# A change to a kernel

A Trainium2 kernel in raw Bass. Each change is traced through the code before it is run; then its result is given, and at the end why.

## The inputs

From the reference program:

~~~python
D_MODEL = 1024
BATCH = 1
SEQ = 256
DEPTH = 1
DEC_BATCH = 8
DEC_SEQ = 1
PAST_LEN = 2048
PAGE_SIZE = 128
MIX_W = D_MODEL
CONV_W = MIX_W // 2
CONV_GROUPS = 4
CONV_K = 3
RET_W = MIX_W // 2
RET_HEADS = 4
RET_HD = RET_W // RET_HEADS
RET_CHUNK = 128
ROPE_BASE = 10000.0
PROJ_W = 3 * CONV_W + 4 * RET_W
N_EXPERTS = 32
TOP_K = 4
D_FF = D_MODEL
SWIGLU_LIMIT = 7.0
SWIGLU_ALPHA = 1.702
EXPERT_BLOCK = 128
RMS_EPS = 1e-6
GN_EPS = 1e-5
kernel_name = "hymba_conv_retention_moe_step"
_drawn_inputs = setup_inputs
def setup_inputs(seed: int = 0) -> dict:
    key = jax.random.key(seed)
    ks = jax.random.split(key, 20)
    f32 = jnp.float32
    nrm = lambda k, s, sc: jax.random.normal(k, s, f32) * sc
    return {
        "x_prompt": nrm(ks[0], (BATCH, SEQ, D_MODEL), 1.0),
        "x_sample": nrm(ks[1], (DEC_BATCH, DEC_SEQ, D_MODEL), 1.0),
        "state_conv": nrm(ks[2], (DEPTH, DEC_BATCH, CONV_K - 1, CONV_W), 1.0),
        "state_ret": nrm(ks[3], (DEPTH, DEC_BATCH, RET_HEADS, RET_HD, RET_HD), 0.5),
        "norm_mix": 1.0 + nrm(ks[4], (DEPTH, D_MODEL), 0.02),
        "w_in": nrm(ks[5], (DEPTH, D_MODEL, PROJ_W), D_MODEL ** -0.5),
        "conv_w": nrm(ks[6], (DEPTH, CONV_K, CONV_W), CONV_K ** -0.5),
        "ret_norm": 1.0 + nrm(ks[7], (DEPTH, RET_W), 0.02),
        "w_out": nrm(ks[8], (DEPTH, MIX_W, D_MODEL), MIX_W ** -0.5),
        "norm_ffn": 1.0 + nrm(ks[9], (DEPTH, D_MODEL), 0.02),
        "w_router": nrm(ks[10], (DEPTH, D_MODEL, N_EXPERTS), D_MODEL ** -0.5),
        "b_router": nrm(ks[11], (DEPTH, N_EXPERTS), 0.01),
        "w_up": nrm(ks[12], (DEPTH, N_EXPERTS, D_MODEL, 2 * D_FF), D_MODEL ** -0.5),
        "b_up": nrm(ks[13], (DEPTH, N_EXPERTS, 2 * D_FF), 0.01),
        "w_down": nrm(ks[14], (DEPTH, N_EXPERTS, D_FF, D_MODEL), D_FF ** -0.5),
        "b_down": nrm(ks[15], (DEPTH, N_EXPERTS, D_MODEL), 0.01),
        "norm_final": 1.0 + nrm(ks[16], (D_MODEL,), 0.02),
    }
def setup_inputs(seed=0):
    import zlib
    import numpy as np
    out = dict(_drawn_inputs(seed))
    spreads = {}
    factors = {'ret_norm': 4.154, 'b_router': 2.799, 'b_up': 8.0, 'b_down': 22.117, 'norm_final': 8.176}
    for name, (base, spread) in spreads.items():
        noise = np.random.default_rng([zlib.crc32(name.encode()), seed]).standard_normal(out[name].shape)
        drawn = base * np.exp(spread * noise) if base else spread * noise
        out[name] = __import__('jax').numpy.asarray(drawn.astype(out[name].dtype))
    for name, factor in factors.items():
        out[name] = (out[name] * factor).astype(out[name].dtype)
    return out
~~~

## The kernel

This version passes the check below. Parts that the changes do not touch are left out, as marked.

~~~python
from contextlib import ExitStack
import concourse.bass as bass
from concourse import mybir
F32 = mybir.dt.float32
BF16 = mybir.dt.bfloat16
I32 = mybir.dt.int32
U32 = mybir.dt.uint32
ALU = mybir.AluOpType
ACT = mybir.ActivationFunctionType
AX = mybir.AxisListType
P = 128
D = 1024
SEQ = 256
NS = 8
T = SEQ + NS
CT = 3
CONV_W = 512
HEADS = 4
HD = 128
CHUNK = 128
PROJ = 7 * 512
E = 32
TOP = 4
FF = 1024
KT = D // P
CAP = 64
# ... lines 27 to 29 left out
RMS_EPS = 1e-6
GN_EPS = 1e-5
W = 256
UC = 4
DC = 2
CPR = UC + DC
FIRST = CPR
RING = 9
TOK = [(0, 128), (128, 128), (256, NS)]
XC, GB, GC, Q, K, V, G = range(7)
ORDER = [K, Q, V, GC, XC, G, GB]
def hybrid_layer(nc, x_prompt, x_sample, state_conv, state_ret, norm_mix, w_in, conv_w, ret_norm, w_out,
# ... lines 42 to 47 left out
    with ExitStack() as top:
        def make(ctx):
            def sb(name, shape, dt=F32):
                return ctx.enter_context(nc.sbuf_tensor(name, shape, dt))
            return sb
        def sem(name):
            return top.enter_context(nc.semaphore(name))
        sb = make(top)
        ring_a = sb("ring_a", [P, FIRST, 4 * FF])
        ring_b = sb("ring_b", [P, RING - FIRST, 4 * FF])
        ident = sb("ident", [P, P])
        slots = sb("slots", [P, P])
        minus_half = sb("minus_half", [P, 1])
        x_tok = sb("x_tok", [P, CT, D])
        h_tok = sb("h_tok", [P, CT, D])
        vec = sb("vec", [P, 104])
        pick = sb("pick", [P, CT, CAP])
        pick_b = sb("pick_b", [P, CT, CAP], BF16)
        xn_s = sb("xn_s", [P, D], BF16)
        rankm = sb("rankm", [P, CT, E])
        gates = sb("gates", [P, CT, E])
        bias_up = sb("bias_up", [P, E, 2, KT])
        counts = sb("counts", [P, E], I32)
        most = sb("most", [P, 1], I32)
        bank = top.enter_context(nc.psum_tensor("bank", [P, 8, 512], F32))
# ... lines 73 to 76 left out
        landed = [sem(f"landed{s}") for s in range(RING)]
        slots_in = sem("slots_in")
        pick_ready = sem("pick_ready")
        out_done = sem("out_done")
        stream = [("u", 0, j) for j in range(UC)]
# ... lines 82 to 85 left out
        def chunk_src(chunk):
            kind, e, j = chunk
            return w_up_v[e, j] if kind == "u" else w_down_v[e, j]
        def last_src(p, c):
            return w_down[0, E - 1, c * 4 * P:(c + 1) * 4 * P, p * 512:(p + 1) * 512].rearrange("(p k) n -> p k n", k=4)
        with ExitStack() as ph:
            sb = make(ph)
            carved = [0, 0]
            def carve(pair, *shape):
                size = int(np.prod(shape))
                view = ring_b[:, pair, carved[pair]:carved[pair] + size]
                carved[pair] += size
                if len(shape) == 2:
# ... lines 99 to 123 stand in the diff
            sample32 = h_tok[0:HEADS * NS, 0, 0:3 * HD].rearrange("p (a d) -> p a d", a=3)
            k_part = h_tok[:, 1, 0:32]
            q_part = h_tok[:, 1, 32:64]
            v_part = h_tok[:, 1, 64:64 + HD]
            o_part = h_tok[:, 1, 192:192 + HD]
            scores = h_tok[:, 2, :].rearrange("p (c h n) -> p c h n", c=2, h=HEADS)
            q_xi = h_tok[:, 0, 512:1024].rearrange("p (h n) -> p h n", h=HEADS)
# ... lines 131 to 140 stand in the diff
            ident_in = sem("ident_in")
            rows_in = sem("rows_in")
            misc_in = sem("misc_in")
            state_in = sem("state_in")
            win = [sem(f"win{s}") for s in range(2)]
            v_chain = sem("v_chain")
            a_chain = sem("a_chain")
            g_chain = sem("g_chain")
# ... lines 149 to 154 left out
            proj_psum = sem("proj_psum")
# ... lines 156 to 174 left out
            mean_psum = sem("mean_psum")
            dev_ready = sem("dev_ready")
            var_psum = sem("var_psum")
            std_ready = sem("std_ready")
            mix_ready = sem("mix_ready")
# ... lines 180 to 189 stand in the diff
            exp_ready = sem("exp_ready")
            mask_ready = sem("mask_ready")
            rank_psum = sem("rank_psum")
            bu_in = sem("bu_in")
            bu_psum = sem("bu_psum")
            bu_ready = sem("bu_ready")
            x_zero = sem("x_zero")
            xn_zero = sem("xn_zero")
            xn_ready = sem("xn_ready")
            xc_used = sem("xc_used")
# ... lines 200 to 212 stand in the diff
            idxf = rt[:, 228:228 + CT * TOP].rearrange("p (c k) -> p c k", c=CT)
            gsum = rt[:, 252:252 + CT]
            mask = rt[:, 256:256 + CT * E].rearrange("p (c e) -> p c e", c=CT)
            ONEH = CT * TOP * E
            onehot = qr[:, :, :].rearrange("p h n -> p (h n)")[:, 0:ONEH].rearrange("p (c k e) -> p c k e", c=CT, k=TOP)
# ... lines 218 to 234 stand in the diff
                sp.wait_ge(snew, 1)
                sp.dma_start(ret_sample[0].rearrange("b h (x d) e -> (b h x) d e", x=4), state).then_inc(state_out, 16)
                sp.wait_ge(ncv_rows, 1)
                sp.dma_start(conv_prompt[0, 0], nc_rows[0:2, :]).then_inc(out_done, 16)
                sp.dma_start(conv_sample[0, :, 1, :], nc_rows[2:2 + NS, :]).then_inc(out_done, 16)
            @block.sync
            def _(sp):
                sp.dma_start(x_tok[:, 0, :], x_prompt[0, 0:P]).then_inc(x_in[0], 16)
                sp.dma_start(ident[:], c_square[:, 0, :]).then_inc(ident_in, 16)
                sp.dma_start(x_tok[:, 1, :], x_prompt[0, P:SEQ]).then_inc(x_in[1], 16)
                sp.wait_ge(x_zero, 1)
                sp.dma_start(x_tok[0:NS, 2, :], x_sample.rearrange("b s d -> (b s) d")).then_inc(x_in[2], 16)
                sp.dma_start(rows[0:8, :], norm_mix.rearrange("a (k p) -> (a k) p", p=P)).then_inc(rows_in, 16)
                sp.dma_start(rows[8:12, :], ret_norm.rearrange("a (k p) -> (a k) p", p=P)).then_inc(rows_in, 16)
                sp.dma_start(rows[12:24, :], conv_w[0].rearrange("j (m p) -> (j m) p", p=P)).then_inc(rows_in, 16)
                sp.dma_start(rows[24:88, :], state_conv[0].rearrange("b j (m p) -> (b j m) p", p=P)).then_inc(rows_in, 16)
                sp.dma_start(rows[88:96, :], norm_ffn.rearrange("a (k p) -> (a k) p", p=P)).then_inc(rows_in, 16)
                sp.dma_start(g_pairs, norm_ffn[0].rearrange("(c n) -> c n", c=4)).then_inc(rows_in, 16)
                sp.dma_start(square[:], c_square[:, 1:8, :]).then_inc(const_in, 16)
                sp.dma_start(rope[:], c_rope).then_inc(const_in, 16)
                sp.dma_start(xi[:], c_xi[:, 0:HEADS, :]).then_inc(const_in, 16)
                sp.dma_start(zeta[:], c_xi[:, HEADS, 0:HEADS]).then_inc(const_in, 16)
                sp.dma_start(route[:], c_route).then_inc(const_in, 16)
                for j in range(2):
                    sp.dma_start(w_ring[:, j], mix_src(j)).then_inc(win[j], 16)
                sp.dma_start(slots[:], c_slots).then_inc(slots_in, 16)
                sp.dma_start(state, state_ret[0].rearrange("b h (x d) e -> (b h x) d e", x=4)).then_inc(state_in, 16)
                sp.dma_start(w_rt[:], w_router[0].rearrange("(k p) e -> p k e", p=P)).then_inc(misc_in, 16)
                sp.dma_start(b_rt[:], b_router.partition_broadcast(P)[:, 0, :]).then_inc(misc_in, 16)
# ... lines 264 to 274 stand in the diff
                            sp.wait_ge(bu_psum, 1)
                        elif j == 13:
                            sp.wait_ge(summed, 5)
                        elif j == 15:
                            store_states(sp)
                        if j % 2 and k < 5:
                            sp.dma_start(ring_a[:, k, :], chunk_src(stream[k])).then_inc(landed[k], 16)
# ... lines 282 to 287 stand in the diff
                pool.memset(x_tok[:, 2, :], 0.0).then_inc(x_zero, 1)
                pool.memset(minus_half[:], -0.5).then_inc(g_chain, 1)
                pool.memset(xn_s[:], 0.0).then_inc(xn_zero, 1)
                chain = [1]
                def root(out, in_, eps, n):
                    chain[0] += 1
                    pool.tensor_scalar(out, in_, eps, None, ALU.add).then_inc(g_chain, 1)
                    pool.wait_ge(g_chain, chain[0])
                    return pool.tensor_tensor(out, out, minus_half[0:n].broadcast_to(list(out.shape)), ALU.pow)
                def scale(summed, at):
                    for c, (t0, n) in enumerate(TOK):
# ... lines 299 to 309 stand in the diff
                    return pe.transpose(out, in_, ident[0:n, 0:n])
                pe.wait_ge(ident_in, 16)
                for k in range(KT):
                    for c, (t0, n) in enumerate(TOK):
                        if k == 0:
                            pe.wait_ge(x_scaled, c + 1)
                        if k == 0 and c == 1:
                            pe.wait_ge(rows_in, 16 * 6)
                            turn(bank[:, 7, 0:96], rows[0:96, :], 96)
                            for pair in range(2):
                                mm = turn(bank[:, 7, 96 + 4 * pair:100 + 4 * pair], g_pairs[:, pair:2 * P - 1 + pair:2], 4)
# ... lines 321 to 325 left out
                def project(j):
                    for m in range(4):
                        i = 4 * j + m
                        slot = i // 2 % 2
# ... lines 330 to 349 left out
                for j in range(2 * FF // P):
                    at = j // 4 * 4 * P + j % 4
# ... lines 352 to 371 left out
                for c in range(2):
                    for h in range(HEADS):
                        at = slice(c * CHUNK, (c + 1) * CHUNK)
# ... lines 375 to 404 left out
                for h in range(HEADS):
                    pe.matmul(bank[:, 4 + h, 0:T], square[:, MEAN, :], tmp[:, h, :],
                              start=True, stop=True).then_inc(mean_psum, 1)
                next(last)
                for h in range(HEADS):
                    pe.wait_ge(dev_ready, h + 1)
                    pe.matmul(bank[:, 4 + h, 0:T], square[:, MEAN, :], vt[:, h, :],
                              start=True, stop=True).then_inc(var_psum, 1)
                next(last)
                pe.wait_ge(std_ready, 1)
                for m in range(4):
                    mm = turn(bank[0:2 + NS, 4, m * P:(m + 1) * P], nc_t[:, m, :], P)
                mm.then_inc(ncv_psum, 1)
# ... lines 418 to 473 stand in the diff
                chain = [0]
                def link(ins):
                    chain[0] += 1
                    ins.then_inc(a_chain, 1)
                    act.wait_ge(a_chain, chain[0])
                for c, (t0, n) in enumerate(TOK):
# ... lines 480 to 482 left out
                    nc.scalar.activation(junk[0:n], x_tok[0:n, c, :].rearrange("p (a b) -> p a b", a=4), ACT.Square,
                                         scale=D ** -0.5, accum_out=small[0:n, c:c + 1]).then_inc(ssq_done, 1)
# ... lines 485 to 487 left out
                nc.scalar.activation(vec[:, 0:96], bank[:, 7, 0:96], ACT.Copy).then_inc(vec_ready, 1)
                act.wait_ge(vec_ready, 1)
                for k in range(KT):
                    act.wait_ge(xnt_psum, k + 1)
                    nc.scalar.activation(xnt[:, k, :], bank[:, k, 0:T], ACT.Copy,
                                         scale=vec[:, k:k + 1]).then_inc(xnt_ready, 1)
# ... lines 494 to 510 left out
                for b, dst in ((0, k_tok), (1, k_tok), (2, v_tok), (3, v_tok)):
                    act.wait_ge(kv_tok_psum, b + 1)
                    for h in range(HEADS):
                        ins = nc.scalar.activation(dst[:, b % 2, h, :], bank[:, 4 + b, h * HD:(h + 1) * HD], ACT.Copy,
                                                   scale=zeta[:, h:h + 1] if b < 2 else 1.0)
# ... lines 516 to 518 left out
                for c in range(2):
                    act.wait_ge(o_psum, c + 1)
                    nc.scalar.activation(tmp[:, :, c * P:(c + 1) * P],
                                         bank[:, 4 + c, :].rearrange("p (h n) -> p h n", h=HEADS),
                                         ACT.Copy).then_inc(o_ready, 1)
                for m in range(4):
                    act.wait_ge(proj_psum, 4 * 5 + m + 1)
                    nc.scalar.activation(sg[:, m, :], bank[:, m, 0:T], ACT.Silu).then_inc(proj_out, 1)
                act.wait_ge(eps_ready, 1)
                for h in range(HEADS):
                    act.wait_ge(var_psum, h + 1)
                    nc.scalar.activation(vt[:, h, :], bank[:, 4 + h, 0:T], ACT.Sqrt,
# ... lines 531 to 568 stand in the diff
                chain = [0]
                def link(ins):
                    chain[0] += 1
                    ins.then_inc(v_chain, 1)
                    dve.wait_ge(v_chain, chain[0])
                tt, ts, stt = nc.vector.tensor_tensor, nc.vector.tensor_scalar, nc.vector.scalar_tensor_tensor
                nc.vector.memset(small[:, 14:15], GN_EPS).then_inc(eps_ready, 1)
                nc.vector.memset(small[:, 6:12], 0.0).then_inc(small_zero, 1)
                for c, (t0, n) in enumerate(TOK):
                    dve.wait_ge(scale_ready, c + 1)
                    ts(h_tok[0:n, c, :], x_tok[0:n, c, :], small[0:n, 3 + c:4 + c], None, ALU.mult).then_inc(x_scaled, 1)
# ... lines 580 to 582 left out
                for k in range(KT):
                    ins = ts(w_rt[:, k, :], w_rt[:, k, :], vec[:, 88 + k:89 + k], None, ALU.mult)
# ... lines 585 to 642 left out
                for h in range(HEADS):
                    ins = stt(out=state1[:, h, :], in0=state1[:, h, :], scalar=float(gammas[h][1]),
# ... lines 645 to 671 left out
                def gate_conv(m):
                    dve.wait_ge(proj_psum, 24 + m + 1)
                    tt(mix_in[:, m, :], mix_in[:, m, :], bank[:, m, 0:T], ALU.mult).then_inc(gated, 1)
                for h in range(HEADS):
                    dve.wait_ge(mean_psum, h + 1)
                    link(tt(tmp[:, h, :], tmp[:, h, :], bank[:, 4 + h, 0:T], ALU.subtract))
                    tt(vt[:, h, :], tmp[:, h, :], tmp[:, h, :], ALU.mult).then_inc(dev_ready, 1)
                gate_conv(0)
                dve.wait_ge(dev_ready, HEADS)
                link(tt(tmp[:, :, :], tmp[:, :, :], sg[:, :, :], ALU.mult))
                gate_conv(1)
                for h in range(HEADS):
                    dve.wait_ge(std_ready, h + 1)
                    link(nc.vector.reciprocal(vt[:, h, :], vt[:, h, :]))
                    tt(mix_in[:, 4 + h, :], tmp[:, h, :], vt[:, h, :], ALU.mult).then_inc(mix_ready, 1)
                    if h == 2:
# ... lines 688 to 738 stand in the diff
                link(nc.vector.tensor_reduce(gates[:], prod.rearrange("p c k e -> p c e k"), AX.X, ALU.add))
        with ExitStack() as ph:
            sb = make(ph)
            xg = sb("xg", [P, 512])
            xs = sb("xs", [P, 2, KT, CAP])
            h_rows = sb("h_rows", [P, FF])
            hb = sb("hb", [P, 2, KT, CAP])
            sig = sb("sig", [P, KT, CAP])
            av = sb("av", [P, KT, CAP])
# ... lines 748 to 752 left out
            b_down_sb = g_fin[0:E, :]
# ... lines 754 to 784 left out
            bd_in = sem("bd_in")
# ... lines 786 to 799 left out
            H, Y, X, HT, C = 0, 2, 3, 4, 6
            YL, CL = (Y, H), (C, HT)
            SUMS = CT * (E + 2)
            LAST = E * CPR
# ... lines 804 to 814 left out
            def each_overflow(eng, greatest, body, at_round=None, after=None):
                k = eng.alloc_register(f"rounds_{eng.engine.name}")
                eng.reg_mov(k, 0)
                with eng.If(greatest > CAP):
                    with eng.Fori(1, OVER) as r:
                        if at_round is not None:
                            at_round(r)
                        with eng.Fori(0, E) as e:
                            count = eng.value_load(counts[0:1, bass.ds(e, 1)], min_val=0, max_val=T)
                            with eng.If(count > r * CAP):
                                body(e, eng.snap(k, min_val=0, max_val=E * OVER))
                                eng.reg_add(k, k, 1)
                    if after is not None:
                        after(eng.snap(k, min_val=0, max_val=E * OVER))
# ... lines 829 to 835 stand in the diff
                        for c in range(2):
                            sp.dma_start(ring(s)[:, c * 2 * FF:(c + 1) * 2 * FF].rearrange("p (k n) -> p k n", k=4),
                                         last_src(s - LAST + 2, c)).then_inc(landed[s % RING] if c == 0 else last_in[s - LAST + 2], 16)
                        continue
                    if s == RING - 1:
# ... lines 841 to 848 stand in the diff
                def overflow(e, k):
                    sp.wait_ge(mm_done, k * CPR + LAST)
                    for j in range(CPR):
                        sp.dma_start(ring(j), w_up_v[e, j] if j < UC else w_down_v[e, j - UC]).then_inc(landed[j], 16)
                each_overflow(sp, greatest_load(sp), overflow)
                for c in range(2):
                    sp.wait_ge(fin_ready, c + 1)
                    sp.wait_ge(fin_rows, c + 1)
                    sp.dma_start(y_prompt[0, c * P:(c + 1) * P, :], h_tok[:, c, :]).then_inc(stored, 16)
                sp.wait_ge(fin_ready, 3)
                sp.wait_ge(fin_rows, 3)
                sp.dma_start(y_sample.rearrange("b s d -> (b s) d"), h_tok[0:NS, 2, :]).then_inc(stored, 16)
# ... lines 861 to 878 left out
            def _(pe):
# ... lines 880 to 899 left out
                def turn_x(n):
                    pe.wait_ge(xg_copied, n + 1)
                    for j in range(4):
                        at = j // 2 * 2 * P + j % 2
# ... lines 904 to 938 left out
                def combine(n, c):
                    t0, m = TOK[c]
# ... lines 941 to 958 left out
                    for half in range(2):
                        at = slice(half * CAP, (half + 1) * CAP)
# ... lines 961 to 969 left out
                def combine_last(p, c):
                    t0, m = TOK[c]
# ... lines 972 to 976 left out
                    for half in range(2):
                        at = slice(half * CAP, (half + 1) * CAP)
# ... lines 979 to 981 left out
                def bias(c):
                    t0, m = TOK[c]
# ... lines 984 to 1083 left out
            def _(act):
# ... lines 1085 to 1117 left out
                def square_part(p, c, done):
                    n = TOK[c][1]
                    nc.scalar.activation(sig[0:n].rearrange("p j s -> p (j s)"), h_tok[0:n, c, p * 512:(p + 1) * 512],
                                         ACT.Square, scale=D ** -0.5,
                                         accum_out=st[0:n, 3 * p + c:3 * p + c + 1]).then_inc(done, 1)
# ... lines 1123 to 1332 left out
    xi = np.zeros((P, HEADS + 1, CHUNK), f)
# ... lines 1334 to 1337 left out
    half = HD // 2
    inv = (f(10000.0) ** (-np.arange(half, dtype=f) / f(half))).astype(f)
    at = np.concatenate([np.arange(SEQ), np.full(NS, 2048)]).astype(f)
# ... lines 1341 to 1345 left out
    route = np.zeros((P, E + CT + 33), f)
# ... lines 1347 to 1351 left out
    slots = np.tile(np.arange(P, dtype=f) % CAP, (P, 1))
# ... lines 1353 to 1358 left out
def build(nc, inputs):
# ... lines 1360 to 1362 left out
    for name, a in [(n, inputs[n]) for n in _INS] + list(consts.items()):
        a = np.ascontiguousarray(a)
        arrays[f"in_{name}"] = a
        args.append(nc.dram_tensor(f"in_{name}", a.shape, mybir.dt.from_np(a.dtype), kind="ExternalInput").ap())
# ... lines 1367 to 1376 left out
~~~

## The check

Each version is built for the chip and then run in the instruction-level simulator with its race detector on. The run must end, and the outputs must be finite and agree with the reference within bounds. A version can fail by a data race, a semaphore race, a deadlock, NaN or inf, wrong values, a read of memory that it has not written, or a refusal by the build. The simulator fills memory that was never written with NaN and refuses most reads of bytes that still belong to an earlier tile.

## Change 1, to the kernel above

~~~diff
--- before.py
+++ after.py
@@ -99,25 +99,26 @@
                     return view.rearrange("p (a b) -> p a b", a=shape[0])
                 return view.rearrange("p (a b c) -> p a b c", a=shape[0], b=shape[1])
             w_ring = ring_b[:, 2, :].rearrange("p (s k w) -> p s k w", s=2, k=KT)
-            xnt = carve(0, KT, T)
             kr = carve(0, HEADS, T)
             rope = carve(0, 2, T)
-            w_rt = carve(0, KT, E)
+            packed = carve(0, 3, NS * HEADS)
+            carved[0] = 2 * FF
+            k_tok = carve(0, 2, HEADS, HD)
+            v_tok = carve(0, 2, HEADS, HD)
             mix_in = carve(1, KT, T)
-            v_tok = carve(1, 2, HEADS, HD)
-            square = carve(1, 7, P)
+            tmp = carve(1, HEADS, T)
+            xi = carve(1, HEADS, CHUNK)
+            w_rt = sb("w_rt", [P, KT, E])
+            xnt = sb("xnt", [P, KT, T])
+            square = sb("square", [P, 7, P])
             qr = sb("qr", [P, HEADS, T])
             vt = sb("vt", [P, HEADS, T])
             sg = sb("sg", [P, HEADS, T])
-            tmp = sb("tmp", [P, HEADS, T])
-            xi = sb("xi", [P, HEADS, CHUNK])
             zeta = sb("zeta", [P, HEADS])
             route = sb("route", [P, E + CT + 33])
             rows = sb("rows", [P, P])
             u_pad = sb("u_pad", [P, HEADS, SEQ + 2])
-            packed = sb("packed", [P, 3, NS * HEADS])
             u_s = sb("u_s", [P, HEADS, NS])
-            k_tok = sb("k_tok", [P, 2, HEADS, HD])
             small = sb("small", [P, 16])
             state = ring_a[:, 5, :].rearrange("p (d e) -> p d e", e=HD)
             outer = ring_a[:, 4, :].rearrange("p (d e) -> p d e", e=HD)
@@ -131,10 +132,14 @@
             state1 = h_tok[:, 1, 512:1024].rearrange("p (h n) -> p h n", h=HEADS)
             g_pairs = k_tok[0:4, 0, 0:2, :].rearrange("p h e -> p (h e)")
             nc_t = sb("nc_t", [P, HEADS, 2 + NS])
-            nc_rows = v_tok[0:2 + NS, 0, :, :].rearrange("p h e -> p (h e)")
+            nc_rows = u_pad[:].rearrange("p h n -> p (h n)")[0:2 + NS, 0:CONV_W]
             b_rt = sb("b_rt", [P, E])
             UPPER, MEAN, ONES, DECAY = 0, 1, 2, 3
-            TOKEN_BANK = ((2, 3, 4), (5, 6, 4))
+            HT0, HTS, COUNT = 5, 4, 0
+            LOGIT, RANK = (7, 7, 0), (1, 1, 4)
+            HT1 = [HT0, HT0, HT0, HT0, 2, 2, 6, 6]
+            wo_slot = [ring_b[:, pair, at:at + 2 * FF].rearrange("p (k w) -> p k w", k=4)
+                       for pair in (0, 2) for at in (0, 2 * FF)]
             decay = square[:, DECAY:DECAY + HEADS, :]
             x_in = [sem(f"x_in{c}") for c in range(CT)]
             const_in = sem("const_in")
@@ -180,10 +185,17 @@
             ncv_ready = sem("ncv_ready")
             ncv_psum = sem("ncv_psum")
             ncv_rows = sem("ncv_rows")
+            wo_in = [sem(f"wo_in{i}") for i in range(4)]
             wo_psum = sem("wo_psum")
-            wo_out = sem("wo_out")
+            ws_psum = sem("ws_psum")
+            hs_copied = sem("hs_copied")
+            hs_in = sem("hs_in")
+            h0_ready = sem("h0_ready")
+            h1_ready = sem("h1_ready")
+            h2_ready = sem("h2_ready")
+            ht_act = sem("ht_act")
+            ht_dve = sem("ht_dve")
             ht_psum1 = sem("ht_psum1")
-            h_ready = sem("h_ready")
             ssq2 = sem("ssq2")
             lg_psum = sem("lg_psum")
             top_ready = sem("top_ready")
@@ -200,13 +212,11 @@
             gated = sem("gated")
             w_rt_ready = sem("w_rt_ready")
             small_zero = sem("small_zero")
-            logits_read = sem("logits_read")
-            lg_copied = sem("lg_copied")
             scale_ready = sem("scale_ready")
             eps_ready = sem("eps_ready")
             state1_out = sem("state1_out")
             state_out = sem("state_out")
-            rt = kr[:, :, :].rearrange("p h n -> p (h n)")
+            rt = qr[:, :, :].rearrange("p h n -> p (h n)")[:, CT * TOP * E:]
             logit = rt[:, 0:CT * E].rearrange("p (c e) -> p c e", c=CT)
             top8 = rt[:, 96:96 + CT * 8].rearrange("p (c e) -> p c e", c=CT)
             gate = rt[:, 216:216 + CT * TOP].rearrange("p (c k) -> p c k", c=CT)
@@ -218,17 +228,22 @@
             prod = vt[:, :, :].rearrange("p h n -> p (h n)")[:, 0:ONEH].rearrange("p (c k e) -> p c k e", c=CT, k=TOP)
             idx8 = sb("idx8", [P, CT, 8], U32)
             b_up_sb = ring_a[0:E, 3, 0:2 * FF]
-            lg_rows = sg[0:E, 0, :]
             junk = u_pad[:, :, 0:256]
+            sg_flat = sg[:].rearrange("p h n -> p (h n)")
+            hs_part = sg_flat[:, 0:2 * P]
+            junk2 = sg_flat[:, 512:1024]
+            h_t = [xnt[:].rearrange("p k t -> p (k t)")[:, c * D:(c + 1) * D].rearrange("p (k t) -> p k t", k=KT)
+                   for c in range(2)]
+            h_t.append(vt[:].rearrange("p h n -> p (h n)")[:, 512:512 + KT * NS].rearrange("p (k t) -> p k t", k=KT))
             block = ph.enter_context(nc.Block())
             w_in_v = w_in[0].rearrange("(k p) n -> p k n", p=P)
-            w_out_v = w_out[0].rearrange("(k p) n -> p k n", p=P)
             def mix_src(j):
-                if j < 2 * len(ORDER):
-                    at = ORDER[j // 2] * 512 + j % 2 * W
-                    return w_in_v[:, :, at:at + W]
-                j -= 2 * len(ORDER)
-                return w_out_v[:, :, j * W:(j + 1) * W]
+                at = ORDER[j // 2] * 512 + j % 2 * W
+                return w_in_v[:, :, at:at + W]
+            def out_src(i):
+                n, late = i // 2, i % 2
+                rows = slice(0, 4 * P) if late else slice(4 * P, 8 * P)
+                return w_out[0, rows, n * 512:(n + 1) * 512].rearrange("(k p) w -> p k w", p=P)
             def store_states(sp):
                 sp.wait_ge(s2_ready, 1)
                 sp.dma_start(ret_prompt[0, 0].rearrange("h d e -> d h e"), state1).then_inc(state1_out, 16)
@@ -264,11 +279,14 @@
                 sp.dma_start(b_up_sb, b_up[0]).then_inc(bu_in, 16)
                 sp.dma_start(conv_sample[0, :, 0, :], state_conv[0, :, 1, :]).then_inc(out_done, 16)
                 for j in range(2, 2 * len(ORDER) + 4):
-                    if j < 2 * len(ORDER) + 2:
+                    if j < 2 * len(ORDER):
                         sp.wait_ge(proj_psum, 2 * (j - 1))
+                        sp.dma_start(w_ring[:, j % 2], mix_src(j)).then_inc(win[j % 2], 16)
                     else:
-                        sp.wait_ge(wo_psum, 2 * (j - 2 * len(ORDER) - 1))
-                    sp.dma_start(w_ring[:, j % 2], mix_src(j)).then_inc(win[j % 2], 16)
+                        i = j - 2 * len(ORDER)
+                        if i >= 2:
+                            sp.wait_ge(proj_psum, 2 * (2 * len(ORDER) - 3 + i))
+                        sp.dma_start(wo_slot[i], out_src(i)).then_inc(wo_in[i], 16)
                     if j >= 5:
                         k = (j - 5) // 2
                         if j == 11:
@@ -282,6 +300,13 @@
                         elif j == 16:
                             sp.wait_ge(state_out, 16)
                             sp.dma_start(ring_a[:, 5, :], chunk_src(stream[5])).then_inc(landed[5], 16)
+                sp.wait_ge(hs_copied, 4)
+                for g in range(4):
+                    sp.dma_start(h_tok[0:NS, 2, :].rearrange("p (n g t) -> p g n t", n=2, g=4)[:, g],
+                                 hs_part[32 * g:32 * g + NS, :].rearrange("p (n t) -> p n t", n=2)).then_inc(hs_in, 16)
+                sp.wait_ge(wo_psum, 4)
+                for s in range(FIRST, RING - 1):
+                    sp.dma_start(ring_b[:, s - FIRST, :], chunk_src(stream[s])).then_inc(landed[s], 16)
                 sp.wait_ge(state1_out, 16)
             @block.gpsimd
             def _(pool):
@@ -299,11 +324,14 @@
                         pool.wait_ge(summed, c + 1)
                         root(small[0:n, at + 3 + c:at + 4 + c], small[0:n, at + c:at + c + 1], RMS_EPS, n).then_inc(scale_ready, 1)
                 scale(ssq_done, 0)
-                pool.wait_ge(ssq2, 2 * CT)
-                chain[0] += 1
-                pool.tensor_tensor(small[:, 9:12], small[:, 6:9], small[:, 9:12], ALU.add).then_inc(g_chain, 1)
-                pool.wait_ge(g_chain, chain[0])
-                root(small[:, 9:12], small[:, 9:12], RMS_EPS, P).then_inc(scale_ready, 1)
+                for i, c in enumerate((0, 2, 1)):
+                    n = TOK[c][1]
+                    pool.wait_ge(ssq2, 2 * i + 2)
+                    chain[0] += 1
+                    pool.tensor_tensor(small[0:n, 9 + c:10 + c], small[0:n, 6 + c:7 + c], small[0:n, 9 + c:10 + c],
+                                       ALU.add).then_inc(g_chain, 1)
+                    pool.wait_ge(g_chain, chain[0])
+                    root(small[0:n, 9 + c:10 + c], small[0:n, 9 + c:10 + c], RMS_EPS, n).then_inc(scale_ready, 1)
             @block.tensor
             def _(pe):
                 def turn(out, in_, n):
@@ -418,56 +446,85 @@
                 next(last)
                 pe.wait_ge(std_ready, 4)
                 pe.wait_ge(ncv_rows, 1)
-                def by_token(m):
-                    pe.wait_ge(wo_out, m + 1)
-                    if m == 4:
-                        pe.wait_ge(h_ready, 3)
-                        pe.wait_ge(ssq2, 3)
-                    for c, (t0, n) in enumerate(TOK):
-                        turn(bank[0:n, TOKEN_BANK[m // 4][c], (m % 4) * P:(m % 4 + 1) * P], xnt[:, m, t0:t0 + n],
-                             P).then_inc(ht_psum1, 1)
-                    if m == 0:
-                        pe.wait_ge(w_rt_ready, 1)
-                    pe.matmul(bank[0:E, 7, 0:T], w_rt[:, m, :], xnt[:, m, :], start=(m == 0),
-                              stop=(m == KT - 1)).then_inc(lg_psum, 1)
-                for m in range(KT):
-                    slot = m // 2 % 2
-                    if m % 2 == 0:
-                        pe.wait_ge(win[slot], 16 * (len(ORDER) + m // 4 + 1))
-                    if m < 2:
-                        pe.wait_ge(gated, 3 + m)
-                    else:
-                        pe.wait_ge(wo_out, m - 1)
-                    for k in (4, 5, 6, 7, 0, 1, 2, 3):
-                        for c, (t0, n) in enumerate(TOK) if k == 0 else ():
-                            pe.matmul(bank[:, m % 2, t0:t0 + n], x_tok[0:n, c, m * P:(m + 1) * P], ident[0:n, 0:n],
-                                      start=False, stop=False)
-                        if m == 0:
-                            if k >= 4:
-                                pe.wait_ge(mix_ready, k - 3)
-                            else:
-                                pe.wait_ge(gated, k + 1)
-                        mm = pe.matmul(bank[:, m % 2, 0:T], w_ring[:, slot, k, m % 2 * P:(m % 2 + 1) * P],
-                                       mix_in[:, k, :], start=(k == 4), stop=(k == 3))
-                    mm.then_inc(wo_psum, 1)
-                    if m:
-                        by_token(m - 1)
-                by_token(KT - 1)
-                pe.wait_ge(lg_copied, 1)
-                for c, (t0, n) in enumerate(TOK):
-                    mm = turn(bank[0:n, 0, c * E:(c + 1) * E], lg_rows[:, t0:t0 + n], E)
-                mm.then_inc(lg_psum, 1)
-                pe.wait_ge(logits_read, 1)
+                def out_rows(c, i):
+                    n, late = i // 2, i % 2
+                    if c == 0:
+                        pe.wait_ge(wo_in[i], 16)
+                    for a in range(4):
+                        if c == 0 and n == 0:
+                            pe.wait_ge(gated, a + 1) if late else pe.wait_ge(mix_ready, a + 1)
+                        k = a if late else 4 + a
+                        mm = pe.matmul(bank[:, 2 * c + n, :], mix_in[:, k, c * P:(c + 1) * P], wo_slot[i][:, a, :],
+                                       start=(late == 0 and a == 0), stop=(late == 1 and a == 3))
+                    if late:
+                        mm.then_inc(wo_psum, 1)
+                def out_samples(i):
+                    n, late = i // 2, i % 2
+                    for a in range(4):
+                        k = a if late else 4 + a
+                        for g in range(4):
+                            mm = pe.matmul(bank[32 * g:32 * g + NS, 4, n * P:(n + 1) * P], mix_in[:, k, SEQ:T],
+                                           wo_slot[i][:, a, g * P:(g + 1) * P],
+                                           start=(late == 0 and a == 0), stop=(late == 1 and a == 3))
+                    if late:
+                        mm.then_inc(ws_psum, 1)
+                def turn_rows(c, n):
+                    for a in range(4):
+                        k = 4 * n + a
+                        b = HT1[k] if c == 1 else HT0 + n
+                        mm = turn(bank[:, b, a * P:(a + 1) * P], h_tok[:, c, k * P:(k + 1) * P], P)
+                    mm.then_inc(ht_psum1, 1)
+                def logits(c, ks):
+                    n = TOK[c][1]
+                    for k in ks:
+                        mm = pe.matmul(bank[0:n, LOGIT[c], 0:E], h_t[c][:, k, 0:n],
+                                       w_rt[:, k, :], start=(k == 0), stop=(k == KT - 1))
+                    return mm
+                def rank(c, which, of, start, stop):
+                    return pe.matmul(bank[:, RANK[c], 0:E], square[:, which, :],
+                                     mask[:, of, :], start=start, stop=stop)
+                pe.wait_ge(gated, 1)
+                for i in range(4):
+                    out_rows(0, i)
+                    out_samples(i)
+                out_rows(1, 0)
+                pe.wait_ge(h0_ready, 2)
+                turn_rows(0, 0)
+                turn_rows(0, 1)
+                out_rows(1, 1)
+                pe.wait_ge(ht_act, 2)
+                pe.wait_ge(w_rt_ready, 1)
+                logits(0, range(KT)).then_inc(lg_psum, 1)
+                pe.wait_ge(h2_ready, 1)
+                pe.wait_ge(hs_copied, 4)
+                for k in range(KT):
+                    mm = turn(bank[:, HTS, k * NS:(k + 1) * NS], h_tok[0:NS, 2, k * P:(k + 1) * P], NS)
+                mm.then_inc(ht_psum1, 1)
+                out_rows(1, 2)
+                pe.wait_ge(ht_act, 3)
+                logits(2, range(KT)).then_inc(lg_psum, 1)
+                pe.wait_ge(h1_ready, 1)
+                turn_rows(1, 0)
                 pe.wait_ge(mask_ready, 1)
-                flat = mask.rearrange("p c e -> p (c e)")
-                pe.matmul(bank[:, 3, 0:CT * E], square[:, UPPER, :], flat, start=True, stop=False)
-                for b in range(1, CT):
-                    mm = pe.matmul(bank[:, 3, b * E:CT * E], square[:, ONES, :], flat[:, 0:(CT - b) * E],
-                                   start=False, stop=(b == CT - 1))
-                mm.then_inc(rank_psum, 1)
-                for c in range(CT):
-                    mm = pe.matmul(bank[:, 4, 0:E], square[:, ONES, :], mask[:, c, :],
-                                   start=(c == 0), stop=(c == CT - 1))
+                rank(0, UPPER, 0, True, True).then_inc(rank_psum, 1)
+                out_rows(1, 3)
+                pe.wait_ge(mask_ready, 2)
+                rank(2, UPPER, 2, True, False)
+                rank(2, ONES, 0, False, True).then_inc(rank_psum, 1)
+                rank(1, ONES, 0, True, False)
+                rank(1, ONES, 2, False, False)
+                pe.wait_ge(h1_ready, 2)
+                turn_rows(1, 1)
+                pe.wait_ge(ht_act, 4)
+                logits(1, range(4))
+                pe.wait_ge(ht_act, 5)
+                pe.wait_ge(ht_dve, 1)
+                logits(1, range(4, KT)).then_inc(lg_psum, 1)
+                pe.wait_ge(mask_ready, 3)
+                rank(1, UPPER, 1, False, True).then_inc(rank_psum, 1)
+                for i, c in enumerate((0, 2, 1)):
+                    mm = pe.matmul(bank[:, COUNT, 0:E], square[:, ONES, :], mask[:, c, :],
+                                   start=(i == 0), stop=(i == CT - 1))
                 mm.then_inc(rank_psum, 1)
             @block.scalar
             def _(act):
@@ -531,38 +588,59 @@
                                          bias=small[:, 14:15]).then_inc(std_ready, 1)
                 act.wait_ge(ncv_psum, 1)
                 nc.scalar.activation(nc_rows, bank[0:2 + NS, 4, :], ACT.Copy).then_inc(ncv_rows, 1)
-                def squares(half):
-                    for c, (t0, n) in enumerate(TOK):
-                        act.wait_ge(ht_psum1, 3 * (4 * half + 3) + c + 1)
-                        i = CT * half + c
-                        if i:
-                            act.wait_ge(ssq2, i)
-                        at = (6, 9)[half] + c
-                        nc.scalar.activation(junk[0:n, 0:2, :], bank[0:n, TOKEN_BANK[half][c], :]
-                                             .rearrange("p (a b) -> p a b", a=2), ACT.Square, scale=D ** -0.5,
-                                             accum_out=small[0:n, at:at + 1]).then_inc(ssq2, 1)
-                for m in range(KT):
-                    act.wait_ge(wo_psum, m + 1)
-                    nc.scalar.activation(xnt[:, m, :], bank[:, m % 2, 0:T], ACT.Copy).then_inc(wo_out, 1)
-                    if m == 0:
-                        act.wait_ge(small_zero, 1)
-                    if m == 4:
-                        squares(0)
-                act.wait_ge(lg_psum, KT)
-                nc.scalar.activation(lg_rows, bank[0:E, 7, 0:T], ACT.Copy).then_inc(lg_copied, 1)
-                squares(1)
-                act.wait_ge(top_ready, 1)
-                nc.scalar.activation(gate, gate, ACT.Exp).then_inc(exp_ready, 1)
-                act.wait_ge(scale_ready, CT + 1)
-                for c, (t0, n) in enumerate(TOK):
-                    act.wait_ge(h_ready, CT + c + 1)
-                    if c == 0:
-                        act.wait_ge(wo_psum, KT)
+                def square_rows(c, n, at):
+                    if at:
+                        act.wait_ge(ssq2, at)
+                    rows = TOK[c][1]
+                    nc.scalar.activation(junk2[0:rows], h_tok[0:rows, c, n * 512:(n + 1) * 512], ACT.Square,
+                                         scale=D ** -0.5, accum_out=small[0:rows, 6 + 3 * n + c:7 + 3 * n + c]
+                                         ).then_inc(ssq2, 1)
+                act.wait_ge(ws_psum, 2)
+                for g in range(4):
+                    nc.scalar.activation(hs_part[32 * g:32 * g + NS, :], bank[32 * g:32 * g + NS, 4, 0:2 * P],
+                                         ACT.Copy).then_inc(hs_copied, 1)
+                for n in range(2):
+                    act.wait_ge(h0_ready, n + 1)
+                    square_rows(0, n, n)
+                for n in range(2):
+                    act.wait_ge(ht_psum1, n + 1)
+                    nc.scalar.activation(h_t[0][:, 4 * n:4 * n + 4, :],
+                                         bank[:, HT0 + n, :].rearrange("p (k t) -> p k t", k=4), ACT.Copy).then_inc(ht_act, 1)
+                act.wait_ge(h2_ready, 1)
+                for n in range(2):
+                    square_rows(2, n, 2 + n)
+                act.wait_ge(ht_psum1, 3)
+                nc.scalar.activation(h_t[2], bank[:, HTS, 0:KT * NS].rearrange("p (k t) -> p k t", k=KT),
+                                     ACT.Copy).then_inc(ht_act, 1)
+                def exponents(i, c):
+                    act.wait_ge(top_ready, i + 1)
+                    nc.scalar.activation(gate[:, c, :], gate[:, c, :], ACT.Exp).then_inc(exp_ready, 1)
+                exponents(0, 0)
+                act.wait_ge(ht_psum1, 4)
+                nc.scalar.activation(h_t[1][:, 0:4, :], bank[:, HT0, :].rearrange("p (k t) -> p k t", k=4),
+                                     ACT.Copy).then_inc(ht_act, 1)
+                act.wait_ge(h1_ready, 1)
+                square_rows(1, 0, 4)
+                exponents(1, 2)
+                act.wait_ge(h1_ready, 2)
+                square_rows(1, 1, 5)
+                act.wait_ge(ht_psum1, 5)
+                nc.scalar.activation(h_t[1][:, 6:8, :], bank[:, HT1[6], 256:512].rearrange("p (k t) -> p k t", k=2),
+                                     ACT.Copy).then_inc(ht_act, 1)
+                def normalize(i, c):
+                    n = TOK[c][1]
+                    act.wait_ge(scale_ready, CT + i + 1)
                     nc.scalar.activation(xn[0:n, c, :], h_tok[0:n, c, :], ACT.Copy,
                                          scale=small[0:n, 9 + c:10 + c]).then_inc(xn_ready, 1)
+                act.wait_ge(wo_psum, 4)
+                normalize(0, 0)
+                normalize(1, 2)
+                normalize(2, 1)
+                exponents(2, 1)
                 act.wait_ge(xn_zero, 1)
-                for c, (t0, n) in enumerate(TOK):
-                    act.wait_ge(xn_ready, c + 1)
+                for i, c in enumerate((0, 2, 1)):
+                    act.wait_ge(xn_ready, i + 1)
+                    n = TOK[c][1]
                     nc.scalar.activation(piece(c, 0)[0:n], xn[0:n, c, :], ACT.Copy)
             @block.vector
             def _(dve):
@@ -688,51 +766,62 @@
                         gate_conv(2)
                 gate_conv(3)
                 link(nc.vector.memset(rt[:, :], 0.0))
+                def add_rows(c, n, done):
+                    dve.wait_ge(wo_psum, 2 * c + n + 1)
+                    at = slice(n * 512, (n + 1) * 512)
+                    tt(h_tok[:, c, at], bank[:, 2 * c + n, :], x_tok[:, c, at], ALU.add).then_inc(done, 1)
+                top = top8[:, :, 0:TOP]
+                iota = route[:, 0:E]
+                def choose(i, c):
+                    n = TOK[c][1]
+                    dve.wait_ge(lg_psum, i + 1)
+                    dve.wait_ge(scale_ready, CT + i + 1)
+                    link(stt(out=logit[0:n, c, :], in0=bank[0:n, LOGIT[c], 0:E],
+                             scalar=small[0:n, 9 + c:10 + c], in1=b_rt[0:n, :], op0=ALU.mult, op1=ALU.add))
+                    link(nc.vector.max(top8[:, c, :], logit[:, c, :]))
+                    link(nc.vector.max_index(idx8[:, c, :], top8[:, c, :], logit[:, c, :]))
+                    tt(gate[:, c, :], top[:, c, :], top8[:, c, 0:1].broadcast_to([P, TOP]), ALU.subtract).then_inc(top_ready, 1)
+                    link(nc.vector.tensor_copy(idxf[:, c, :], idx8[:, c, 0:TOP]))
+                    link(tt(onehot[:, c], iota.rearrange("p (a e) -> p a e", a=1).broadcast_to([P, TOP, E]),
+                            idxf[:, c, :].rearrange("p (k a) -> p k a", a=1).broadcast_to([P, TOP, E]), ALU.is_equal))
+                    ins = nc.vector.tensor_reduce(mask[:, c, :], onehot[:, c].rearrange("p k e -> p e k"), AX.X, ALU.add)
+                    if c == 2:
+                        link(ins)
+                        ins = tt(mask[:, c, :], mask[:, c, :], route[:, E + c:E + c + 1].broadcast_to([P, E]), ALU.mult)
+                    ins.then_inc(mask_ready, 1)
+                def place_tokens(i, c):
+                    dve.wait_ge(mask_ready, i + 1)
+                    dve.wait_ge(rank_psum, i + 1)
+                    link(stt(out=rankm[:, c, :], in0=bank[:, RANK[c], 0:E], scalar=1.0,
+                             in1=mask[:, c, :], op0=ALU.add, op1=ALU.mult))
+                    link(ts(rankm[:, c, :], rankm[:, c, :], -1.0, None, ALU.add))
+                    return tt(pick[:, c, :], slots[:, 0:CAP], rankm[:, c, 0:1].broadcast_to([P, CAP]), ALU.is_equal)
+                add_rows(0, 0, h0_ready)
+                add_rows(0, 1, h0_ready)
+                dve.wait_ge(hs_in, 64)
+                tt(h_tok[0:NS, 2, :], h_tok[0:NS, 2, :], x_tok[0:NS, 2, :], ALU.add).then_inc(h2_ready, 1)
+                add_rows(1, 0, h1_ready)
+                choose(0, 0)
+                dve.wait_ge(slots_in, 16)
+                link(place_tokens(0, 0))
+                choose(1, 2)
                 dve.wait_ge(state1_out, 16)
-                for half in range(2):
-                    for c, (t0, n) in enumerate(TOK):
-                        dve.wait_ge(ht_psum1, 3 * (4 * half + 3) + c + 1)
-                        dve.wait_ge(ssq2, CT * half + c + 1)
-                        nc.vector.tensor_copy(h_tok[0:n, c, half * 512:(half + 1) * 512],
-                                              bank[0:n, TOKEN_BANK[half][c], :]).then_inc(h_ready, 1)
-                dve.wait_ge(scale_ready, CT + 1)
-                dve.wait_ge(lg_psum, KT + 1)
-                for c, (t0, n) in enumerate(TOK):
-                    ins = stt(out=logit[0:n, c, :], in0=bank[0:n, 0, c * E:(c + 1) * E], scalar=small[0:n, 9 + c:10 + c],
-                              in1=b_rt[0:n, :], op0=ALU.mult, op1=ALU.add)
-                ins.then_inc(logits_read, 1)
-                dve.wait_ge(logits_read, 1)
-                for c in range(CT):
-                    link(nc.vector.max(top8[:, c, :], logit[:, c, :]))
-                    nc.vector.max_index(idx8[:, c, :], top8[:, c, :], logit[:, c, :]).then_inc(v_chain, 1)
-                    chain[0] += 1
-                top = top8[:, :, 0:TOP]
-                tt(gate, top, top8[:, :, 0:1].broadcast_to([P, CT, TOP]), ALU.subtract).then_inc(top_ready, 1)
-                dve.wait_ge(v_chain, chain[0])
-                link(nc.vector.tensor_copy(idxf, idx8[:, :, 0:TOP]))
-                iota = route[:, 0:E]
+                add_rows(1, 1, h1_ready)
+                dve.wait_ge(ht_psum1, 5)
+                nc.vector.tensor_copy(h_t[1][:, 4:6, :], bank[:, HT1[4], 0:256].rearrange("p (k t) -> p k t", k=2)
+                                      ).then_inc(ht_dve, 1)
+                link(place_tokens(1, 2))
+                for a in (32, 64):
+                    nc.vector.tensor_copy(rankm[a:a + NS, 2, :], rankm[0:NS, 2, :])
+                choose(2, 1)
+                place_tokens(2, 1).then_inc(pick_ready, 1)
                 each = [P, CT * TOP, E]
-                link(tt(onehot.rearrange("p c k e -> p (c k) e"), iota.rearrange("p (a e) -> p a e", a=1).broadcast_to(each),
-                        idxf.rearrange("p c (k a) -> p (c k) a", a=1).broadcast_to(each), ALU.is_equal))
-                link(nc.vector.tensor_reduce(mask, onehot.rearrange("p c k e -> p c e k"), AX.X, ALU.add))
-                tt(mask, mask, route[:, E:E + CT].rearrange("p (c a) -> p c a", a=1).broadcast_to([P, CT, E]),
-                   ALU.mult).then_inc(mask_ready, 1)
-                dve.wait_ge(exp_ready, 1)
+                dve.wait_ge(exp_ready, CT)
                 link(nc.vector.tensor_reduce(gsum, gate, AX.X, ALU.add))
                 link(nc.vector.reciprocal(gsum, gsum))
                 link(tt(gate, gate, gsum.rearrange("p (c a) -> p c a", a=1).broadcast_to([P, CT, TOP]), ALU.mult))
-                dve.wait_ge(rank_psum, 1)
-                link(stt(out=rankm[:], in0=bank[:, 3, 0:CT * E].rearrange("p (c e) -> p c e", c=CT), scalar=1.0,
-                         in1=mask, op0=ALU.add, op1=ALU.mult))
-                link(ts(rankm[:], rankm[:], -1.0, None, ALU.add))
-                dve.wait_ge(slots_in, 16)
-                tt(pick[:], slots[:, 0:CAP].rearrange("p (a s) -> p a s", a=1).broadcast_to([P, CT, CAP]),
-                   rankm[:, :, 0:1].broadcast_to([P, CT, CAP]), ALU.is_equal).then_inc(pick_ready, 1)
-                dve.wait_ge(pick_ready, 1)
-                for a in (32, 64):
-                    nc.vector.tensor_copy(rankm[a:a + NS, 2, :], rankm[0:NS, 2, :])
-                dve.wait_ge(rank_psum, 2)
-                link(nc.vector.tensor_copy(counts[:], bank[:, 4, 0:E]))
+                dve.wait_ge(rank_psum, CT + 1)
+                link(nc.vector.tensor_copy(counts[:], bank[:, COUNT, 0:E]))
                 link(nc.vector.tensor_reduce(most[:], counts[:], AX.X, ALU.max))
                 link(tt(prod.rearrange("p c k e -> p (c k) e"), onehot.rearrange("p c k e -> p (c k) e"),
                         gate.rearrange("p c (k a) -> p (c k) a", a=1).broadcast_to(each), ALU.mult))
@@ -829,7 +918,8 @@
                 return eng.snap(k, min_val=0, max_val=E * OVER)
             @block.sync
             def _(sp):
-                for s in range(FIRST, LAST):
+                sp.dma_start(b_down_sb, b_down[0]).then_inc(bd_in, 16)
+                for s in (RING, RING - 1, *range(RING + 1, LAST)):
                     if s >= RING:
                         sp.wait_ge(mm_done, s - RING + 1)
                     if s >= LAST - 2:
@@ -841,8 +931,6 @@
                         sp.wait_ge(xg_psum, 2)
                         sp.wait_ge(split_done, CT)
                     sp.dma_start(ring(s), chunk_src(stream[s])).then_inc(landed[s % RING], 16)
-                    if s == FIRST:
-                        sp.dma_start(b_down_sb, b_down[0]).then_inc(bd_in, 16)
                     if s == 2 * RING:
                         sp.dma_start(g_fin[:], norm_final.rearrange("(a d) -> a d", a=1)
                                      .partition_broadcast(P)[:, 0, :]).then_inc(gf_in, 16)
~~~

### Trace

**1. The diff, in order.**
- Buffers: `w_rt`, `xnt` and `square` become own tensors. `packed`, `k_tok` and `v_tok` go to ring_b pair 0, and `tmp` and `xi` to pair 1. `nc_rows` moves into `u_pad`, and `rt` into the tail of `qr`.
- New bank names are `HT0, HTS, COUNT`, `LOGIT`, `RANK` and `HT1`. `wo_slot` gives four half-pair views, with new semaphores and `h_t`, `hs_part` and `junk2`.
- SP: four `wo_in` loads, four `hs_in` moves, and chunks 6 and 7 loaded in the first block.
- Pool: the second scale is per block, in order 0, 2, 1.
- PE, ACT, DVE: the output projection is by token, then transposes, logits, ranks and counts per block.
- Second block: `b_down` is loaded first, and the ring order is 9, 8, 10, and so on.

**2. Carving.** Pair 0: kr 1056 + rope 528 + packed 96 = 1680, below `carved[0] = 2 * FF` = 2048. Then 1024 + 1024 gives 4096 exactly. Pair 1: 2112 + 1056 + 512 = 3680. All fit.

**3. SBUF total.** Top: ring 147456, ident and slots 1024, minus_half 4, x_tok and h_tok 24576, vec 416, pick 768, pick_b 384, xn_s 2048, rankm and gates 768, bias_up 2048, counts and most 132. That is 179624. Phase: w_rt 1024, xnt 8448, square 3584, qr/vt/sg 12672, zeta 16, route 268, rows 512, u_pad 4128, u_s 128, small 64, nc_t 160, b_rt 128, idx8 96, or 31228. The sum is 210852. The Trainium skill's SBUF page gives about 208 KiB usable, and of this rough figure 2140 bytes remain. Lines 73 to 76 are hidden.

**4. Do the `wo_slot` loads overwrite live data?** i=2 waits `proj_psum` 26, when columns 24 and 25 have finished with w_ring slot 0. i=3 waits 28, for slot 1. i=0 and i=1 add no wait. Standing before them are `proj_psum` 24 and `summed` 5. They overwrite kr, rope, packed, then k_tok and v_tok. Whether PE has finished the scores and state matmuls by then is decided in hidden lines 330 to 404 and 585 to 642. This stays open as a possible race.

**5. SP progress.** i=0 and i=1 are issued before `store_states` waits for `ncv_rows`. i=2 and i=3 come after it, and PE passes `ncv_rows` without needing any `wo_in`. No cycle. Chunks 6 and 7 wait `wo_psum` 4. By then mix_in and every slot have been read, while `w_rt`, `square` and `rt` no longer live in ring_b.

**6. `nc_rows` in `u_pad`.** ACT writes it after `ncv_psum`. PE issued those transposes after `std_ready` 1, which follows DVE's `dev_ready`, so conv reads earlier on DVE's FIFO are behind it; those conv lines are hidden. The store that reads it ends on `out_done`, and no printed first-block line waits for that. Could the next phase reuse the bytes too soon? The earlier version also had no printed wait before chunk 7 overwrote the old place, on the same queue. That settles nothing about engine writes: a small open doubt resting on the block exit.

**7. Output projection.** PE waits `gated` 1, then i=0 writes bank 0 with k=4..7 after `mix_ready` 1..4. i=1 waits `gated` 1..4 and finishes, so `wo_psum` is 1. i=2,3 use bank 1, giving 2; c=1 uses banks 2 and 3, giving 3 and 4. This equals DVE's `2 * c + n + 1`. `out_src` gives rows 512.. for late=0 and 0.. for late=1, matching k.

**8. Samples.** `bank[32 * g:32 * g + NS, 4, ...]` has M=8 and N=128. Each g has its own quadrant. n=1's start clears bits after n=0's group is complete, and the data stay, as the skill's PSUM page says. PE passed `std_ready` 4 and `ncv_rows`, so bank 4's old readers are done. The TensorE page names 96 as a column tile start. The move maps column n·512+g·128+t through `(n g t)`, correct. `hs_in` reaches 64, as DVE waits.

**9. Transposes and logits.** `ht_psum1`: block 0 gives 1 and 2, samples 3, block 1 gives 4 and 5. Banks 5 and 6 go to ACT, `ht_act` 1 and 2, then logits(0) in bank 7. HTS bank 4 waits `hs_copied` 4. Logits(2) in bank 0 follow `h0_ready` 2. turn_rows(1,0) reuses bank 5 after `ht_act` 2. turn_rows(1,1) uses bank 2 columns 0:256 and bank 6 columns 256:512, after `h1_ready` 2. The copies read exactly those columns.

**10. Ranks.** rank(0) writes bank 1 after DVE's h0 read. Does rank(1) start in bank 1 before place_tokens(0,0) reads it? PE waits `mask_ready` 2, and DVE makes that only after the linked read. No other matmul enters bank 1 until UPPER closes the group. rank(2) uses bank 4 after `ht_act` 3. Logits(1) in bank 7 follow `mask_ready` 1, behind the logit read. COUNT bank 0 follows `mask_ready` 3. Ranks run 0, 2, 1 throughout, so slots stay unique.

**11. Cycle search.** DVE choose(0) needs logits(0) and `ssq2` 2. place(0) needs rank_psum 1, for which PE needs `h1_ready` 1, given before choose(0). ACT exponents(1,2) needs choose(1), which needs logits(2) after `ht_act` 3, before any exponent wait. add_rows(1,1) needs out_rows(1,3), issued after mask_ready 1. ACT's copy of bank 6 needs `ht_psum1` 5; PE then needs ht_act 5 and ht_dve 1, both available. scale_ready 4, 5, 6 come from ssq2 2, 4, 6. It ends.

**12. DVE and ACT details.** `small_zero` lost its ACT wait, but h0_ready follows that memset on DVE. rt needs 352 of 672 columns. `hs_part` 0:256 and `junk2` 512:1024 in sg are disjoint; h_t[2] at vt 512:576 clears prod's 384. choose links each reader. `exp_ready` reaches CT. State1 is protected by `state1_out` before add_rows(1,1), and add_rows(1,0) touches only columns 0:512. rankm copies follow the linked pick. Block 2's invalid rows are masked by route column E+2.

**13. Second block.** Slot 0 for s=9 waits `mm_done` 1. That needs chunk 0, not chunk 8. Then s=8 waits the gather. Chunks 6 and 7 are not loaded twice. b_down was already issued near the start with no wait of its own.

**14. Weighing.** No certain fault appears. The riskiest new access is rank(1)'s start in bank 1, closed by `pe.wait_ge(mask_ready, 2)`. Still open are the unwaited wo_slot loads over kr and k_tok, the nc_rows reuse and the narrow space. The forecast is a pass, with a race as the likeliest alternative.

Verdict before the run: it passes the check (chance of passing: 77 in 100).

### Result

The version passed the check. It also gave the right result on a Trainium2 chip.

## Why change 1 passed

A near version failed with a data race:

~~~text
PsumBankConflict: PSUM bank conflict (core 0): Activation READ(bank) and the earlier PE WRITE(bank) both use PSUM bank 4, partitions 0-31, and nothing orders them: the earlier instruction is PE instruction #376 and engine Activation is only synchronized with PE instructions through #367.
Prior Instruction I-623 :  PE Matmult out=[dt.float32@bank_set+2176:[[4096, 8], [1, 128]]] in=[dt.float32@ring_b_set+8704:[[12288, 128], [1, 128]], dt.float32@ring_b_set+5672:[[12288, 128], [1, 8]]] start_tensor_calc=False stop_tensor_calc=False tile_size=(128, 32) tile_position=(0, 0) 
[cut]
~~~

From that version to this one (the hunks that bear on the fault; 10 others are left out):

~~~diff
--- before.py
+++ after.py
@@ -300,5 +301,5 @@
                             sp.wait_ge(state_out, 16)
                             sp.dma_start(ring_a[:, 5, :], chunk_src(stream[5])).then_inc(landed[5], 16)
-                sp.wait_ge(hs_copied, 8)
+                sp.wait_ge(hs_copied, 4)
                 for g in range(4):
                     sp.dma_start(h_tok[0:NS, 2, :].rearrange("p (n g t) -> p g n t", n=2, g=4)[:, g],
@@ -593,9 +596,8 @@
                                          scale=D ** -0.5, accum_out=small[0:rows, 6 + 3 * n + c:7 + 3 * n + c]
                                          ).then_inc(ssq2, 1)
-                for n in range(2):
-                    act.wait_ge(ws_psum, n + 1)
-                    for g in range(4):
-                        nc.scalar.activation(hs_part[32 * g:32 * g + NS, n * P:(n + 1) * P],
-                                             bank[32 * g:32 * g + NS, 4, n * P:(n + 1) * P], ACT.Copy).then_inc(hs_copied, 1)
+                act.wait_ge(ws_psum, 2)
+                for g in range(4):
+                    nc.scalar.activation(hs_part[32 * g:32 * g + NS, :], bank[32 * g:32 * g + NS, 4, 0:2 * P],
+                                         ACT.Copy).then_inc(hs_copied, 1)
                 for n in range(2):
                     act.wait_ge(h0_ready, n + 1)
~~~

PSUM bank 4 is where this could most easily have broken. `out_samples` puts both sample halves there, on partitions 0-7, 32-39, 64-71 and 96-103, at columns `n * P:(n + 1) * P`.

The near version's ACT waited `act.wait_ge(ws_psum, n + 1)`, so it copied the n=0 columns after `ws_psum` 1. PE's n=1 matmuls stood behind `pe.wait_ge(wo_in[i], 16)` for the weights, but behind no wait on ACT's copies. The named write starts at `bank_set+2176` = 4·512 + 128, which is bank 4, column 128: the g=0 product for n=1, on partitions 0-31's quadrant. The columns are disjoint, but the Trainium skill's PSUM page makes the unit bank × quadrant, and the message reports exactly that. The ACT read is likely the n=0, g=0 copy, since the message does not name it.

The passing version waits `act.wait_ge(ws_psum, 2)`. PE increments it the second time on the last `mm` of i=3, after every sample matmul, and then each copy reads both halves. Four copies make `hs_copied` 4, as SP waits. The next PE writes into bank 4, the HTS transposes, stand behind `pe.wait_ge(hs_copied, 4)`.

The trace in hindsight. The forecast was right, but the trace never tested the ACT read of bank 4 against the n=1 matmuls. Step 8 checked the old readers, the quadrants, the cleared bits, the column map and the `hs_in` count, and step 14 named rank(1) in bank 1 instead.

Step 3 is false: "route 268". The shape `E + CT + 33` is 68 floats, 272 bytes, so "31228" should be 31232, "210852" should be 210856 and "2140 bytes remain" should be 2136.

Steps 4 and 6 rested on left-out lines. The passed check settles, for the simulator, the `wo_slot` loads over `kr` and `k_tok`, the `nc_rows` reuse and the space doubt.

To carry over. When an engine starts to copy one part of a PSUM bank on an early semaphore count, check whether PE still writes other columns of the same bank and quadrant. The wait must cover the last such matmul, not only the one that finished the columns being read, unless PE waits for the copy before those writes.
